# A change to a kernel

A Trainium2 kernel in raw Bass. Each change is traced through the code before it is run; then its result is given, and at the end why.

## The inputs

From the reference program:

~~~python
D_MODEL = 1024
BATCH = 1
SEQ = 256
DEPTH = 2
CHUNK = 64
PLE_DIM = 256
RMS_EPS = 1e-6
LRU_WIDTH = D_MODEL // 2
LRU_BLOCKS = 8
LRU_BLOCK = LRU_WIDTH // LRU_BLOCKS
CONV_WIDTH = 4
LRU_C = 8.0
ATT_HEADS = 8
ATT_HEAD_DIM = 64
ATT_WIDTH = ATT_HEADS * ATT_HEAD_DIM
IDX_HEADS = 8
IDX_DIM = 64
MAX_TOP_K = 256
Q_BLOCK = 128
N_BUCKETS = 32
MAX_DISTANCE = 128
EV_SPLIT = (LRU_WIDTH, LRU_WIDTH, ATT_WIDTH, ATT_WIDTH, ATT_WIDTH, IDX_HEADS * IDX_DIM, IDX_DIM, IDX_HEADS)
EV_IN = LRU_WIDTH * 2 + ATT_WIDTH * 3 + IDX_HEADS * IDX_DIM + IDX_DIM + IDX_HEADS
EV_OUT = LRU_WIDTH + ATT_WIDTH
RET_HEADS = 8
RET_QK_DIM = D_MODEL // RET_HEADS
RET_V_DIM = 2 * D_MODEL // RET_HEADS
RET_QK_WIDTH = RET_HEADS * RET_QK_DIM
RET_V_WIDTH = RET_HEADS * RET_V_DIM
OD_SPLIT = (RET_QK_WIDTH, RET_QK_WIDTH, RET_V_WIDTH, RET_V_WIDTH)
OD_IN = 2 * RET_QK_WIDTH + 2 * RET_V_WIDTH
ROPE_BASE = 10000.0
GN_EPS = 1e-5
N_GROUPS = 4
EXPERTS_PER_GROUP = 8
TOP_K_EXPERTS = 2
~~~

The reference program's inputs, by name, type and shape:

~~~text
x: float32 [1, 256, 1024]
p: float32 [2, 1, 256, 256]
rel_bias: float32 [32, 8]
mix_norm_g: float32 [2, 1024]
ffn_norm_g: float32 [2, 1024]
ple_norm_g: float32 [2, 1024]
ev_w_in: float32 [1, 1024, 3144]
ev_conv_w: float32 [1, 4, 512]
ev_conv_b: float32 [1, 512]
ev_lru_wa: float32 [1, 8, 64, 64]
ev_lru_ba: float32 [1, 512]
ev_lru_wx: float32 [1, 8, 64, 64]
ev_lru_bx: float32 [1, 512]
ev_lru_lambda: float32 [1, 512]
ev_q_norm_g: float32 [1, 64]
ev_k_norm_g: float32 [1, 64]
ev_w_out: float32 [1, 1024, 1024]
od_w_in: float32 [1, 1024, 6144]
od_gn_g: float32 [1, 2048]
od_w_out: float32 [1, 2048, 1024]
moe_w_group: float32 [2, 1024, 4]
moe_w_expert: float32 [2, 1024, 32]
moe_w_gate: float32 [2, 32, 1024, 512]
moe_w_up: float32 [2, 32, 1024, 512]
moe_w_down: float32 [2, 32, 512, 1024]
ple_w_up: float32 [2, 256, 1024]
ple_w_gate: float32 [2, 1024, 1024]
~~~

## The kernel

This version passes the check below. Parts that the changes do not touch are left out, as marked.

~~~python
from contextlib import ExitStack
import concourse.bass as bass
from concourse import mybir
ALU = mybir.AluOpType
ACT = mybir.ActivationFunctionType
F32 = mybir.dt.float32
I32 = mybir.dt.int32
BF16 = mybir.dt.bfloat16
AX = mybir.AxisListType.X
ds = bass.ds
P = 128
D = 1024
KD = D // P
S = 256
NT = S // P
BLK = 512
SLOT = KD * BLK
RING = 6
NSLOT = 10
# ... lines 20 to 28 left out
NE = 32
LAST = NE - 1
# ... lines 31 to 35 left out
TOK = 32
UNITS = S // TOK
QUARTERS = 4
QD = D // QUARTERS
# ... lines 40 to 43 left out
BANKS = 8
# ... lines 45 to 57 left out
        self.at, self.turn, used = {}, {}, [0] * (NSLOT + 1)
# ... lines 59 to 66 left out
    return e % DEPTH if kind != GATE or e < DEPTH else (e - 1) % DEPTH
def earlier(l, kind, j):
    apart = DEPTH if kind == GATE else LAST
# ... lines 70 to 77 stand in the diff
LAST_BANKS = {"rout_01": "yT3_0", "rout_10": "yT3_1"}
OUT_READS = "b", "d", "c", "b2", "c2"
OUT_JOBS = [{i: f"{w}_{i}" for i in "abcd"} | {f"{i}2": f"{r}_{n}" for i, n in (("a", "00"), ("b", "01"), ("c", "10"))}
            for w, r in (("out", "out"), ("last", "rout"))]
OUT_TILES = ((1, 2, 3, 7), (4, 5, 6, 8)), ((9, 10, 11, 12), (13, 14, 15, 16))
GATE_LAG, BACK_LAG = 1, 3
HEAD_STEPS = NH + BACK_LAG
def pe_jobs():
    jobs = []
# ... lines 87 to 94 stand in the diff
    jobs += ["kn0", "kn1", "xa0", "xa1"] + [f"logit{t}_{c}" for t in range(NT) for c in range(4)]
    jobs += ["ga0", "ga1"] + [f"lru{m}" for m in range(4)] + ["v0"]
    jobs += ["probT00_0", "probT10_0", "probT11_0", "v1", "probT00_1", "probT10_1", "probT11_1", "pv0", "pv1"]
    jobs += [f"out_{i}" for i in ("a", "00", "b", "d", "c", "01", "10")] + ["gain0"]
    jobs += moe(0) + after(0) + first_tile
# ... lines 100 to 115 left out
def banks_of(jobs):
    fixed = {}
    for l in range(2):
# ... lines 119 to 122 left out
        fixed |= {f"mixT1_{i}{j}": 2 * i + j for i in range(2) for j in range(2)}
        fixed |= {f"acc{l}_{q}": q for q in range(QUARTERS)}
        fixed |= {f"out_{i}": b for b, i in enumerate(("00", "d", "10", "gain", "a", "01", "c", "b")) if i != "gain"}
        fixed |= {f"mixT0_{i}{j}": 2 * i + j for i in range(2) for j in range(2)} | {f"iq{i}": 4 + i for i in range(4)}
        fixed |= {"rstd": 0, "ikw": 1, "bias": 3, "gain0": 3, "rq0_0": 0, "rq1_0": 1, "rq0_1": 2, "rq1_1": 3}
        fixed |= {f"rg{c}_{i}": 4 + "abdc".index(i[0]) for c in range(4) for i in PRODUCTS}
# ... lines 129 to 136 stand in the diff
        if name in fixed:
            b = fixed[name]
        elif name in LAST_BANKS:
# ... lines 140 to 144 left out
        bank[name], turn[name] = b, used[b]
    return bank, turn
def trunk(nc, x, ple_norm_g, ev_w_in, ev_w_out, od_w_in, od_w_out, moe_w_gate, moe_w_up, moe_w_down, ple_w_up,
# ... lines 148 to 154 left out
    with ExitStack() as ctx:
        def sb(name, shape, dt=F32):
            return ctx.enter_context(nc.sbuf_tensor(name, shape, dt))
        def sem(name):
            return ctx.enter_context(nc.semaphore(name))
# ... lines 160 to 164 left out
        xT = sb("xT", [P, KD, S])
# ... lines 166 to 168 left out
        ident, before, ones, headmean = (cmain[:, i * P:(i + 1) * P] for i in range(4))
# ... lines 170 to 195 left out
        ps = ctx.enter_context(nc.psum_tensor("ps", [P, BANKS, 512], F32))
# ... lines 197 to 270 left out
        A11, A21, A12, A22 = (xT[:, HALF * i:HALF * i + HALF, t * P:(t + 1) * P] for i in range(2) for t in range(NT))
        ple = view(0, NT, D)
        sig = view(2 * D, 2 * NT, BLK)
        gate_part, gate_rest = (view(D + BLK * i, BLK, base=xn) for i in range(2))
        GS1, GS2, GS3, GS4 = (view((NSLOT - RING) * SLOT + BLK * i, HALF, P) for i in range(4))
        GT2, GT3 = (view(2 * SLOT + HALF * BLK * i, HALF, BLK) for i in range(2))
        def gate_quarters(l):
            return [held(loads.at[f"gate{l}_{i}"], HALF, D)[:, :, BLK * j:BLK * j + BLK] for i in range(2) for j in range(2)]
        def fourth_gate_tile(l):
            return held(0, HALF, BLK) if l else gate_quarters(0)[2]
# ... lines 281 to 293 left out
        shareT = view(o, S); o += 256
        yb = view(o, QD); o += 256
        landed = [sem(f"landed{i}") for i in range(NSLOT + 1)]
        weights_landed = [[sem(f"{w}_landed{j}") for w in ("gate", "up", "down")] for j in range(DEPTH)]
        spare_landed = sem("spare_landed")
        h_seeded, lent_landed, quarter_read = sem("h_seeded"), sem("lent_landed"), sem("quarter_read")
        gate_piece_landed = [sem(f"gate_piece_landed{i}") for i in range(4)]
# ... lines 301 to 314 left out
        stored, half_ready = sem("stored"), sem("half_ready")
# ... lines 316 to 320 left out
        xn_ready = sem("xn_ready")
        relu_ready, relu_used = sem("relu_ready"), sem("relu_used")
# ... lines 323 to 329 stand in the diff
        z_ready, az_ready = sem("z_ready"), sem("az_ready")
        gelu_in, gelu_tanh = sem("gelu_in"), sem("gelu_tanh")
# ... lines 332 to 342 left out
        picked_full, gu_full, share_full, y_full = (sem("picked_full"), sem("gu_full"), sem("share_full"), sem("y_full"))
        tanh_done, share_taken, y_taken = sem("tanh_done"), sem("share_taken"), sem("y_taken")
# ... lines 345 to 351 stand in the diff
        rot_parts, rot_ready = sem("rot_parts"), sem("rot_ready")
        inner_ready = sem("inner_ready")
        out_sums_ready, out_tiles_ready, out_parts_used = sem("out_sums_ready"), sem("out_tiles_ready"), sem("out_parts_used")
# ... lines 355 to 361 stand in the diff
            eng.wait_ge(bank_full[BANK[name]], TURN[name])
        def emptied(name, ins):
            ins.then_inc(bank_free[BANK[name]], 1)
        def taken(eng, name):
            eng.wait_ge(bank_free[BANK[name]], TURN[name])
        def units(l, e):
            return UNITS * (NE * l + 1) + e * UNITS
# ... lines 369 to 378 left out
            def sync(self):
                self.eng.wait_ge(self.sem, self.n)
# ... lines 381 to 404 left out
        def _(sync):
# ... lines 406 to 428 left out
            def expert_read(l, kind, e):
                sync.wait_ge(y_full if kind == DOWN else gu_full, units(l, e) + UNITS)
# ... lines 431 to 449 left out
            def last_halves(l, kind):
                k = (KF if kind == DOWN else KD) // 2
                dst = held(EXPERT_SLOTS[l][LAST % DEPTH][kind], *((KF, D) if kind == DOWN else (KD, BLK)))
                for i in range(2):
                    sync.dma_start(dst[:, i * k:(i + 1) * k, :], (eg, eu, ed)[kind][l][:, LAST, i * k:(i + 1) * k, :]).then_inc(
# ... lines 455 to 460 left out
            for i, landing in enumerate((iq_half_landed, landed[loads.at["iq"]])):
                ks = slice(HALF * i, HALF * i + HALF)
                sync.dma_start(dst[:, ks, :], src[:, ks, :]).then_inc(landing, 16)
# ... lines 464 to 481 left out
            for l in range(2):
# ... lines 483 to 504 left out
                sync.wait_ge(h_seeded, QUARTERS * (l + 1))
# ... lines 506 to 526 left out
                for kind in (UP, DOWN):
                    expert_read(l, kind, LAST - DEPTH)
                    last_halves(l, kind)
                for e in range(NE - DEPTH, NE):
                    for kind in range(3):
# ... lines 532 to 542 stand in the diff
            def begin(name):
                j = next_job[0]
                assert JOBS[j] == name, (JOBS[j], name)
# ... lines 546 to 551 left out
            def arrived(name):
                pe.wait_ge(landed[loads.at[name]], 16 * loads.turn[name])
                return name
            def transposes(name, sources, base=0):
                b = begin(name)
                for i, src in enumerate(sources):
                    ins = nc.tensor.transpose(b[:, i * P:(i + 1) * P], src, ident)
                end(name, ins)
# ... lines 560 to 577 left out
            def out_product(l, pair, i):
                B11, T1, B21, B22 = out_quarters(l, pair)
                A11, A21, A12, A22 = out_rows[l][pair]
                S1, S2, S3, S4 = out_sums[l][pair]
                T2, T3 = out_tiles[l][pair]
                lhs, rhs = {"a": (A11, B11), "a2": (A12, B21), "b": (S1, T1), "d": (S2, T2), "c": (S3, T3), "b2": (S4, B22),
# ... lines 584 to 592 left out
                half = HALF if l else HALF // 2
# ... lines 594 to 731 left out
            def moe(l):
# ... lines 733 to 778 left out
                def gather(ready, by):
                    if ready is not None:
                        pe.wait_ge(pick_ready, ready)
                    for t in range(NT):
                        for q in range(QUARTERS):
                            ins = nc.tensor.matmul(ps[TOK * q:TOK * q + TOK, 4, 0:QD], pick[:, t, :],
                                                   xn_t[:, t, q * QD:(q + 1) * QD], start=t == 0, stop=t == NT - 1)
                    ins.then_inc(picked_full, by)
# ... lines 787 to 822 left out
                def down(nn, j, by, peeled=None):
# ... lines 824 to 826 left out
                    for k in range(KF):
                        if peeled == LAST and k % (KF // 2) == 0:
                            pe.wait_ge(half_landed[1][k // (KF // 2)], 16 * (l + 1))
                        for q in range(QUARTERS):
                            ins = nc.tensor.matmul(ps[TOK * q:TOK * q + TOK, 7, 0:QD], hidT[:, k, :],
                                                   wd[:, k, q * QD:(q + 1) * QD], start=k == 0, stop=k == KF - 1)
                    ins.then_inc(y_full, by)
                def combine(by):
                    for t in range(NT):
                        for q in range(QUARTERS):
                            ins = nc.tensor.matmul(ps[:, q, t * QD:(t + 1) * QD], shareT[TOK * q:TOK * q + TOK, t * P:(t + 1) * P],
# ... lines 838 to 848 stand in the diff
                    down(n, j, UNITS, peeled)
                    pe.wait_ge(share_taken, u + UNITS)
# ... lines 851 to 856 stand in the diff
                        u = units(l, e)
                        gather(pick_units(l, e) + c, 1)
                        pe.wait_ge(xe_ready, u + c)
                        gate_up(n, j, 1, peeled)
# ... lines 861 to 867 left out
                    if peeled == 0:
                        pe.sem_inc(quarter_read, 2)
                def experts(one):
                    for e in range(EARLY):
                        one(e, (e // DEPTH, e // DEPTH), e % DEPTH, e)
                    with pe.Fori(0, (LAST - EARLY) // DEPTH) as it:
                        for j in range(DEPTH):
# ... lines 875 to 888 stand in the diff
                        if i in needs and ks[0] == 0:
# ... lines 890 to 912 stand in the diff
                            gate_product(i, range(2, HALF))
                        else:
                            gate_product(i)
# ... lines 916 to 922 left out
                for q in range(1, QUARTERS):
                    begin(f"acc{l}_{q}")
                    pe.sem_inc(bank_full[BANK[f"acc{l}_{q}"]], 1)
                pe.wait_ge(info_ready, l + 1)
                count = pe.value_load(most[0:1, l:l + 1], min_val=0, max_val=S)
                at = next_job[0]
                pe.br_cond(count < TOK + 1, on_true=f"narrow{l}", on_false=f"wide{l}")
                with nc.body(f"narrow{l}", valid_engines=[pe.engine]):
                    experts(step)
                    onward = pe.mark_branch_hint_location()
                    after()
                    pe.br(f"combined{l}").branch_hint(onward)
                with nc.body(f"wide{l}", valid_engines=[pe.engine]):
# ... lines 936 to 941 stand in the diff
            def first_rows(t):
                pe.wait_ge(xn_ready, NT + t + 1)
# ... lines 944 to 959 left out
            def products(m):
                arrived(SEVEN[m])
                B11, T1, B21, B22 = quarters(m)
                operands = {"a": (A11, B11), "c": (S3, T3), "b": (S1, T1), "d": (S2, T2), "a2": (A12, B21), "b2": (S4, B22),
                            "c2": (A22, T4)}
                tiles = {"c": 1, "b": 2, "d": 3, "c2": 4}
                for i in PRODUCTS:
# ... lines 967 to 970 left out
                    lhs, rhs = operands[i]
                    for k in range(HALF):
                        ins = nc.tensor.matmul(b, lhs[:, k, :], rhs[:, k, :], start=k == 0 and len(i) == 1, stop=k == HALF - 1,
                                               skip_group_check=True)
# ... lines 975 to 981 left out
            def rg_product(c, i):
                B11, T1, B21, B22 = rg_quarters(c)
                lhs, rhs = {"a": (A11, B11), "b": (S1, T1), "d": (S2, RT2), "c": (S3, B11), "a2": (A12, B21), "b2": (S4, B22),
# ... lines 985 to 989 left out
                for k in range(HALF):
                    ins = nc.tensor.matmul(b, lhs[:, k, :], rhs[:, k, :], start=k == 0 and len(i) == 1, stop=k == HALF - 1,
                                           skip_group_check=True)
# ... lines 993 to 1049 left out
        def _(act):
            a = Steps(act, act_step)
            sc = nc.scalar
# ... lines 1053 to 1061 left out
            def copy_out(name, dst, src, scale=1.0):
                full(act, name)
                emptied(name, sc.activation(dst, src, ACT.Copy, scale=scale))
# ... lines 1065 to 1138 left out
            sc.activation(gsq, gsq, ACT.Tanh, scale=GELU_C).then_inc(gelu_tanh, 1)
# ... lines 1140 to 1142 left out
            sc.activation(tz, thr, ACT.Tanh).then_inc(az_ready, 1)
            act.wait_ge(usq_ready, 1)
            sc.activation(tz, tz, ACT.Sqrt).then_inc(uroot_ready, 1)
            copy_out("v0", v_t[:, 0, :], bank("v0"))
            sc.activation(sp[:, 0, :], sp[:, 4, :], ACT.Exp, scale=-1.0).then_inc(exp_loaded, 1)
# ... lines 1148 to 1157 left out
            for s in (tanh_done, share_taken, y_taken):
                act.sem_inc(s, UNITS)
            def mixed(t):
                scaled_half(f"mixT1_{t}1", gmix[:, 1, :], t)
            def moe(l):
# ... lines 1163 to 1169 left out
                def seed(q):
                    sc.activation(ps[:, q, :].rearrange("p (t n) -> p t n", t=NT), h[:, :, q * QD:(q + 1) * QD],
                                  ACT.Copy).then_inc(h_seeded, 1)
# ... lines 1173 to 1180 left out
                sc.activation(ex, ex, ACT.Exp).then_inc(rexp_ready, 1)
                embedded(1, 1)
                act.wait_ge(info_ready, l + 1)
                def tanh(value, by):
                    act.wait_ge(gu_full, value)
                    sc.activation(th[0:2 * TOK].rearrange("p b n -> p (b n)"), ps[0:2 * TOK, 5, 0:2 * P], ACT.Tanh,
                                  scale=0.5).then_inc(tanh_done, by)
                def take_share(value, by):
                    act.wait_ge(share_full, value)
                    sc.activation(shareT, ps[:, 6, 0:S], ACT.Copy).then_inc(share_taken, by)
                def take_y(value, by):
                    act.wait_ge(y_full, value)
# ... lines 1193 to 1220 stand in the diff
                        sc.activation(own, own, ACT.Tanh, scale=0.5).then_inc(gate_tanh_ready, 1)
                    if n == 1 and l == 0:
                        norm(2, lambda t: (h_ready, NT * 2 + t + 1), (0,))
# ... lines 1224 to 1227 left out
            def turned_out(j):
                i, c = divmod(j, 2)
                for t in range(NT):
                    name = f"{ROTATED[j]}T_{t}"
                    copy_out(name, rkT[:, i, 4 * c:4 * c + 4, t * P:(t + 1) * P],
                             bank(name).rearrange("p (h s) -> p h s", h=4))
# ... lines 1234 to 1246 left out
            for c in range(4):
# ... lines 1248 to 1255 left out
                sc.activation(rota[:, 0, 0, :], rota[:, 0, 1, :], ACT.Tanh, scale=0.5).then_inc(gtanh_ready, 1)
                taken(act, f"rg{c}_c2")
                act.wait_ge(rg_corner, c + 1)
                sc.activation(rota[:, 1, 0, :], rota[:, 1, 1, :], ACT.Tanh, scale=0.5).then_inc(gtanh_ready, 1)
# ... lines 1260 to 1263 left out
        def _(dve):
# ... lines 1265 to 1279 left out
            def out_tile(l, pair, n):
                B11, T1, B21, B22 = out_quarters(l, pair)
# ... lines 1282 to 1285 left out
                ve.tensor_tensor(out, left, right, ALU.subtract).then_inc(out_tiles_ready, 1)
            def out_sum(l, pair, n):
                A11, A21, A12, A22 = out_rows[l][pair]
# ... lines 1289 to 1292 left out
                ve.tensor_tensor(out, left, right, ALU.subtract if n else ALU.add).then_inc(out_sums_ready, 1)
            def out_arrived(*names):
                for name in names:
                    dve.wait_ge(landed[loads.at[name]], 16 * loads.turn[name])
            def out_read_by(l, i):
                dve.wait_ge(out_read, len(OUT_READS) * l + OUT_READS.index(i) + 1)
# ... lines 1299 to 1505 left out
            def moe(l):
# ... lines 1507 to 1550 left out
                ve.tensor_tensor(ex[:, :, NG + 1:], allowed, top[:, :, 0:1].to_broadcast([P, NT, NE]),
                                 ALU.subtract).then_inc(rlog_ready, 1)
# ... lines 1553 to 1560 left out
                dve.sem_inc(info_ready, 1)
                taken(dve, f"count{l}")
                dve.sem_inc(rk_ready, 1)
                ve.tensor_tensor(pick, bc(iota[:, 1:1 + TOK], 1, [P, NT, TOK]),
                                 rk[:, 0, :, 0:1].to_broadcast([P, NT, TOK]), ALU.is_equal).then_inc(first_pick, 1)
# ... lines 1566 to 1580 left out
                def turn_picked(value, pick_value, turn, by):
                    dve.wait_ge(picked_full, pick_value)
                    ve.transpose(xe, ps[:, 4, 0:QD].rearrange("p (m k) -> p k m", k=KD)).then_inc(xturn_done, by)
# ... lines 1584 to 1602 left out
                def scaled():
                    for half in ("00", "01", "10", "11"):
                        taken(dve, f"up{l}_{half}")
                    dve.wait_ge(gu_full, units(l, DEPTH) + UNITS)
# ... lines 1607 to 1610 left out
                    ve.tensor_scalar(nrm[:, 2:4], nrm[:, 0:2], 1.0 / D, EPS, ALU.mult, ALU.add).then_inc(ple_ms_ready, 1)
                    dve.wait_ge(ple_rstd_ready, l + 1)
                    dve.wait_ge(pleg_loaded, 32 * (l + 1))
                    for n in range(2 * NT):
                        t, half = divmod(n, 2)
                        cols = slice(half * BLK, (half + 1) * BLK)
# ... lines 1617 to 1622 left out
                at = v.n
                with dve.If(count < TOK + 1):
                    turn_narrow(0)
                    weighed()
                    with dve.Fori(0, EARLY) as e:
                        hidden_narrow(e)
                        turn_narrow(e + 1)
                    scaled()
# ... lines 1631 to 1636 stand in the diff
                    weighed()
                    with dve.Fori(0, EARLY) as e:
                        with dve.Fori(1, UNITS + 1) as c:
                            turn_picked(units(l, e) + c, pick_units(l, e) + UNITS + c, done(l, e) + c, 1)
                            hidden(units(l, e) + c, 1)
                    scaled()
                    with dve.Fori(EARLY, NE) as e:
# ... lines 1644 to 1659 stand in the diff
                    ve.tensor_tensor(out, left, right, op).then_inc(gate_sums_ready, 1)
                def weight_part(out, left, right, after):
                    if after:
                        dve.wait_ge(gate_tiles_ready, 4 * l + after)
                    ve.tensor_tensor(out, left, right, ALU.subtract).then_inc(gate_tiles_ready, 1)
                def part_sum(out, other, job, last=True):
                    full(dve, f"gate{l}_{job}")
                    ins = ve.tensor_tensor(out, other, bank(f"gate{l}_{job}"), ALU.add)
                    if last:
                        emptied(f"gate{l}_{job}", ins)
                        dve.wait_ge(bank_free[BANK[f"gate{l}_{job}"]], TURN[f"gate{l}_{job}"])
                    else:
                        v(ins)
                        v.sync()
                def tanh_input(t, half, other, job):
                    part_sum(sig[:, 2 * t + half, :], other, job)
# ... lines 1676 to 1725 stand in the diff
                    part_sum(gate_rest, gate_part, "b")
                    tanh_input(0, 1, gate_rest, "b2")
                    gated(1)
                    next_rows(0)
                    part_sum(gate_part, gate_part, "c", False)
                    tanh_input(1, 1, gate_rest, "c")
                    mixed(0)
                    tanh_input(1, 0, gate_part, "c2")
                    gated(2)
                    gated(3)
                    next_rows(1)
                    mixed(1)
# ... lines 1738 to 1747 stand in the diff
                    gated(3)
            moe(0)
            def token_sums():
                ve.tensor_tensor(S1, A21, A22, ALU.add).then_inc(sums_ready, 1)
                ve.tensor_tensor(S3, A11, A21, ALU.subtract).then_inc(sums_ready, 1)
                dve.wait_ge(sums_ready, 2)
                ve.tensor_tensor(S2, S1, A11, ALU.subtract).then_inc(sums_ready, 1)
                dve.wait_ge(sums_ready, 3)
                ve.tensor_tensor(S4, A12, S2, ALU.subtract).then_inc(sums_ready, 1)
            def third_tile(m):
                dve.wait_ge(landed[loads.at[SEVEN[m]]], 16 * loads.turn[SEVEN[m]])
                B11, B12, B21, B22 = quarters(m)
                ve.tensor_tensor(T3, B22, B12, ALU.subtract).then_inc(tiles_ready, 1)
            def first_tile(m):
                B11, B12, B21, B22 = quarters(m)
                ve.tensor_tensor(B12, B12, B11, ALU.subtract).then_inc(tiles_ready, 1)
            def second_tile(m):
                B11, T1, B21, B22 = quarters(m)
                dve.wait_ge(tiles_ready, 4 * m + 2)
                ve.tensor_tensor(T2, B22, T1, ALU.subtract).then_inc(tiles_ready, 1)
            def fourth_tile(m):
                B11, T1, B21, B22 = quarters(m)
                dve.wait_ge(tiles_ready, 4 * m + 3)
                ve.tensor_tensor(T4, B21, T2, ALU.subtract).then_inc(tiles_ready, 1)
# ... lines 1772 to 1783 left out
            for c in range(2):
                for t in range(NT):
# ... lines 1786 to 1789 left out
                    dve.sem_inc(rot_parts, 1)
# ... lines 1791 to 1794 left out
            def rg_first(c):
                dve.wait_ge(landed[loads.at[f"rg{c}"]], 16 * loads.turn[f"rg{c}"])
                B11, B12, B21, B22 = rg_quarters(c)
                ve.tensor_tensor(B12, B12, B11, ALU.subtract).then_inc(rg_tiles, 1)
            def rg_second(c):
                B11, T1, B21, B22 = rg_quarters(c)
                dve.wait_ge(rg_tiles, 4 + 3 * c)
                ve.tensor_tensor(RT2, B22, T1, ALU.subtract).then_inc(rg_tiles, 1)
            def rg_third_and_fourth(c):
                B11, T1, B21, B22 = rg_quarters(c)
                dve.wait_ge(rg_tiles, 5 + 3 * c)
                full(dve, f"rg{c}_a")
                ve.tensor_tensor(B11, RT2, B11, ALU.subtract).then_inc(rg_tiles, 1)
                full(dve, f"rg{c}_b")
                ve.tensor_tensor(T1, B21, RT2, ALU.subtract).then_inc(rg_tiles, 1)
# ... lines 1810 to 1825 left out
            def gated_rows(c, t):
# ... lines 1827 to 1831 left out
                cols = ro[:, t, c * 512:(c + 1) * 512]
# ... lines 1833 to 2091 left out
    half = P // 2
# ... lines 2093 to 2136 left out
~~~

## The check

Each version is built for the chip and then run in the instruction-level simulator with its race detector on. The run must end, and the outputs must be finite and agree with the reference within bounds. A version can fail by a data race, a semaphore race, a deadlock, NaN or inf, wrong values, a read of memory that it has not written, or a refusal by the build. The simulator fills memory that was never written with NaN and refuses most reads of bytes that still belong to an earlier tile.

## Change 1, to the kernel above

~~~diff
--- before.py
+++ after.py
@@ -70,8 +70,10 @@
     return l * sum(ring_turn(kind, e) == j for e in range(NE) if e != apart)
 ROTATED = ("rq0", "rq1", "rk0", "rk1")
 PRODUCTS = "a", "c", "b", "d", "a2", "b2", "c2"
-GATE_ORDER = ("a", "a2", "b", "d", "b2", "c", "c2"), ("a", "b", "d", "c", "b2", "c2", "a2")
-GATE_PARTS = (((0, 0), (0, 1), (1, 1), (1, 0)), ((1, 1), (0, 1), (1, 0), (0, 0)))
+GATE_ORDER = ("a", "a2", "b", "d", "b2", "c", "c2"), ("a", "e", "b2", "b", "d", "c", "c2", "a2", "e2")
+GATE_SUMS = (1, 2, 3, 4), (1, 2, 4, 3)
+GATE_ENDS = ((0, BLK),), ((0, QD), (QD, BLK))
+GATE_PARTS = (((0, 0), (0, 1), (1, 1), (1, 0)), ((0, 1), (1, 1), (1, 0), (0, 0)))
 HALF = KD // 2
 RG_STEPS = ("a", "b", "d"), ("c", "a2", "b2", "c2")
 SEVEN = ("rk0", "rk1", "rv0", "rv1", "rv2", "rv3")
@@ -87,8 +89,7 @@
     xt = lambda w: [f"{w}_{c}" for c in range(4)]
     moe = lambda l: ([f"up{l}_00", f"ffnT{l}_00", f"ffnT{l}_01", f"route{l}_0", f"ffnT{l}_10", f"ffnT{l}_11", f"up{l}_01",
                       f"route{l}_1", f"up{l}_10", f"acc{l}_0", f"count{l}", f"up{l}_11"] + [f"acc{l}_{q}" for q in range(1, QUARTERS)])
-    after = lambda l: ([f"hT{l}_00", f"hT{l}_01", f"gate{l}_a", f"hT{l}_10", f"hT{l}_11"] +
-                       [f"gate{l}_{i}" for i in GATE_ORDER[l][1:]])
+    after = lambda l: [f"gate{l}_{i}" for i in GATE_ORDER[l]]
     first_tile = ["mixT1_00", "mixT1_01"]
     jobs += [f"mixT0_{t}{c}" for t in range(NT) for c in range(2)] + [f"iq{m}" for m in range(4)] + ["rstd", "ikw", "bias"]
     jobs += ["q0", "iwT"] + [f"dots{t}_{c}" for t in range(NT) for c in range(4)] + ["q1", "k0", "qn0", "qn1", "k1"]
@@ -129,8 +130,7 @@
         fixed |= {f"ret{i}": 0 for i in range(NH)} | {f"ro{i}": 1 + i % 2 for i in range(NH)}
         fixed |= {f"yT{c}_{t}": 0 if (c, t) == (3, 1) else 3 for c in range(4) for t in range(NT)}
         fixed |= {f"last_{i}": b for i, b in zip("abdc", (4, 6, 7, 1))} | {"rout_00": 5, "gain1": 2}
-        fixed |= {f"hT{l}_00": 4, f"hT{l}_01": 5, f"hT{l}_10": 7, f"hT{l}_11": 4}
-        fixed |= {f"gate{l}_{i}": b for i, b in (("a", 6), ("a2", 6), ("b", 7), ("d", 0), ("b2", 1), ("c", 2), ("c2", 3))}
+        fixed |= {f"gate{l}_{i}": b for i, b in (("a", 4), ("a2", 4), ("e", 5), ("e2", 5), ("b", 6), ("d", 0), ("b2", 1), ("c", 2), ("c2", 3))}
     bank, turn, used = {}, {}, [0] * BANKS
     following = 0
     for name in jobs:
@@ -323,7 +323,6 @@
         mask_ready, bias_masked = sem("mask_ready"), sem("bias_masked")
         qstd_ready, qk_normed, eps_ready = sem("qstd_ready"), sem("qk_normed"), sem("eps_ready")
         exp_loaded = sem("exp_loaded")
-        bank_read = sem("bank_read")
         lamexp_ready, lamabs_ready = sem("lamexp_ready"), sem("lamabs_ready")
         pads_zero = sem("pads_zero")
         conv_ready = sem("conv_ready")
@@ -345,7 +344,9 @@
         xturn_done, xe_ready, gated_done, hid_done, hidT_ready = (sem("xturn_done"), sem("xe_ready"), sem("gated_done"),
                                                                   sem("hid_done"), sem("hidT_ready"))
         combined = sem("combined")
-        sum_left, sum_right = sem("sum_left"), sem("sum_right")
+        early_out, early_turned, early_taken = sem("early_out"), sem("early_turned"), sem("early_taken")
+        turned_sum, turned_added = sem("turned_sum"), sem("turned_added")
+        rows_out = sem("rows_out")
         ple_scaled = sem("ple_scaled")
         gate_sums_ready, gate_tiles_ready = sem("gate_sums_ready"), sem("gate_tiles_ready")
         gate_sum_ready, gate_tanh_ready = sem("gate_sum_ready"), sem("gate_tanh_ready")
@@ -355,7 +356,6 @@
         sums_ready, tiles_ready, values_ready = sem("sums_ready"), sem("tiles_ready"), sem("values_ready")
         gn_ready, gn_root = sem("gn_ready"), sem("gn_root")
         gtanh_ready, ret_y_ready = sem("gtanh_ready"), sem("ret_y_ready")
-        ro_ready = sem("ro_ready")
         def bank(name):
             return ps[:, BANK[name], :]
         def full(eng, name):
@@ -532,11 +532,12 @@
                         holder[EXPERT_SLOTS[l][ring_turn(kind, e)][kind]] = expert_read, l, kind, e
             for name, _ in loads.plain[2]:
                 plain(name)
-            for n, (t, half) in enumerate(GATE_PARTS[1]):
-                cols = slice(half * BLK, (half + 1) * BLK)
+            stores = [(t, half * BLK + lo, half * BLK + hi) for t, half in GATE_PARTS[1]
+                      for lo, hi in (GATE_ENDS[1] if (t, half) == (0, 0) else ((0, BLK),))]
+            for n, (t, lo, hi) in enumerate(stores):
                 sync.wait_ge(half_ready, n + 1)
-                sync.dma_start(out[0, t * P:(t + 1) * P, cols], h[:, t, cols]).then_inc(stored, 16)
-            sync.wait_ge(stored, 32 * NT)
+                sync.dma_start(out[0, t * P:(t + 1) * P, lo:hi], h[:, t, lo:hi]).then_inc(stored, 16)
+            sync.wait_ge(stored, 16 * len(stores))
         @block.tensor
         def _(pe):
             next_job = [0]
@@ -838,11 +839,32 @@
                                                    yb[TOK * q:TOK * q + TOK, :], start=False, stop=True,
                                                    skip_group_check=True)
                     ins.then_inc(combined, by)
+                def turn_early_sums():
+                    for t in range(NT):
+                        for c in range(2):
+                            pe.wait_ge(early_out, 2 * NT * (l + 1))
+                            pe.wait_ge(early_taken, 2 * NT * l + 2 * t)
+                            for i in range(4):
+                                k = 4 * c + i
+                                ins = nc.tensor.transpose(ps[:, 6 + c, i * P:(i + 1) * P], h[:, t, k * P:(k + 1) * P], ident)
+                            ins.then_inc(early_turned, 1)
+                def combine_turned():
+                    for c in range(2):
+                        for q in range(QUARTERS):
+                            ins = nc.tensor.matmul(ps[:, 4 + q, c * S:(c + 1) * S], yb[TOK * q:TOK * q + TOK, c * P:(c + 1) * P],
+                                                   shareT[TOK * q:TOK * q + TOK, :], start=True, stop=True)
+                    ins.then_inc(turned_sum, 1)
                 def step(e, n, j, peeled=None):
                     u, p = units(l, e), pick_units(l, e)
+                    if peeled == LAST:
+                        turn_early_sums()
                     pe.wait_ge(xe_ready, u + UNITS)
                     gate_up(n, j, UNITS, peeled)
-                    gather(p + 2 * UNITS, UNITS)
+                    if peeled == LAST:
+                        pe.sem_inc(picked_full, UNITS)
+                        pe.wait_ge(early_taken, 2 * NT * (l + 1))
+                    else:
+                        gather(p + 2 * UNITS, UNITS)
                     pe.wait_ge(share_ready, done(l, e) + UNITS)
                     turn_share(UNITS)
                     pe.wait_ge(hidT_ready, u + UNITS)
@@ -851,6 +873,8 @@
                     pe.wait_ge(y_taken, u + UNITS)
                     if peeled == 0:
                         pe.wait_ge(h_seeded, QUARTERS * (l + 1))
+                    if peeled == LAST:
+                        combine_turned()
                     combine(UNITS)
                 def chunks(e, n, j, peeled=None):
                     with pe.Fori(1, UNITS + 1) as c:
@@ -875,14 +899,22 @@
                             one(it * DEPTH + EARLY + j, (it + (EARLY - 1 + j) // DEPTH, it + (EARLY + j) // DEPTH),
                                 (EARLY + j) % DEPTH)
                     one(LAST, (LAST // DEPTH, LAST // DEPTH), LAST % DEPTH, LAST)
+                def turn_rows_out():
+                    pe.sem_inc(early_turned, 2 * NT)
+                    pe.wait_ge(rows_out, 2 * NT * (l + 1))
+                    for q in range(QUARTERS):
+                        for c in range(2):
+                            for t in range(NT):
+                                at = c * S + t * P
+                                k = 2 * q + c
+                                ins = nc.tensor.transpose(ps[:, 4 + q, at:at + P], h[:, t, k * P:(k + 1) * P], ident)
+                    ins.then_inc(turned_sum, 1)
                 def after():
-                    def turn_sums(t, c):
-                        pe.wait_ge((sum_left, sum_right)[c], NT * l + t + 1)
-                        transposes(f"hT{l}_{t}{c}", [h[:, t, k * P:(k + 1) * P] for k in range(4 * c, 4 * c + 4)])
                     B11, T1, B21, B22 = gate_quarters(l)
-                    operands = {"a": (A11, B11), "a2": (A12, B21), "b": (GS1, T1), "d": (GS2, GT2), "b2": (GS4, B22),
-                                "c": (GS3, GT3), "c2": (A22, fourth_gate_tile(l))}
-                    needs = {"b": (1, 1), "d": (2, 2), "b2": (4, 2), "c": (3, 3), "c2": (4, 4)}
+                    operands = {"a": (A11, B11), "a2": (A12, B21), "e": (A11, B11), "e2": (A12, B21), "b": (GS1, T1),
+                                "d": (GS2, GT2), "b2": (GS4, B22), "c": (GS3, GT3), "c2": (A22, fourth_gate_tile(l))}
+                    needs = {"b": (1, 1), "d": (2, 2), "b2": (GATE_SUMS[l].index(4) + 1, 0), "c": (GATE_SUMS[l].index(3) + 1, 3),
+                             "c2": (0, 4)}
                     def gate_product(i, ks=range(HALF)):
                         name = f"gate{l}_{i}"
                         b = bank(name) if ks[0] else begin(name)
@@ -890,23 +922,21 @@
                             pe.wait_ge(gate_sums_ready, 4 * l + needs[i][0])
                             pe.wait_ge(gate_tiles_ready, 4 * l + needs[i][1])
                         lhs, rhs = operands[i]
+                        cols = slice(*GATE_ENDS[l][i[0] == "e"]) if i[0] in "ae" else slice(0, BLK)
                         for k in ks:
-                            if i in ("a", "a2") and k % 2 == 0:
-                                pe.wait_ge(gate_piece_landed[2 * (i == "a2") + k // 2], 16 * (l + 1))
-                            ins = nc.tensor.matmul(b, lhs[:, k, :], rhs[:, k, :], start=k == 0 and i != "a2",
-                                                   stop=k == HALF - 1, skip_group_check=True)
+                            if i in ("a", "a2", "b2") and k % 2 == 0:
+                                pe.wait_ge(gate_piece_landed[2 * (i != "a") + k // 2], 16 * (l + 1))
+                            ins = nc.tensor.matmul(b[:, 0:cols.stop - cols.start], lhs[:, k, :], rhs[:, k, cols],
+                                                   start=k == 0 and i not in ("a2", "e2"), stop=k == HALF - 1,
+                                                   skip_group_check=True)
                         if ks[-1] == HALF - 1:
                             end(name, ins)
-                    for c in range(2):
-                        turn_sums(0, c)
-                    taken(pe, f"hT{l}_00")
-                    gate_product("a", range(2))
-                    for c in range(2):
-                        turn_sums(1, c)
-                    gate_product("a", range(2, HALF))
-                    for i in GATE_ORDER[l][1:]:
+                    pe.wait_ge(turned_added, 3 * l + 2)
+                    for i in GATE_ORDER[l]:
                         if i == "a2":
-                            taken(pe, f"hT{l}_01")
+                            pe.wait_ge(turned_added, 3 * l + 3)
+                        if i in ("b", "b2", "d", "c", "c2"):
+                            pe.wait_ge(rows_out, 2 * NT * (l + 1))
                         if (l, i) == (0, "c2"):
                             gate_product(i, range(2))
                             first_rows(0)
@@ -936,6 +966,7 @@
                     next_job[0] = at
                     pe.wait_ge(h_seeded, QUARTERS * (l + 1))
                     experts(chunks)
+                    turn_rows_out()
                     after()
                     pe.br(f"combined{l}")
                 nc.switch_bb(f"combined{l}")
@@ -1193,28 +1224,41 @@
                     sc.activation(yb, ps[:, 7, 0:QD], ACT.Copy).then_inc(y_taken, by)
                 count = act.value_load(most[0:1, l:l + 1], min_val=0, max_val=S)
                 with act.If(count < TOK + 1):
-                    with act.Fori(0, NE) as e:
+                    with act.Fori(0, LAST) as e:
                         for take in (tanh, take_share, take_y):
                             take(units(l, e) + UNITS, UNITS)
+                    for t in range(NT):
+                        act.wait_ge(combined, UNITS * (NE * l + LAST))
+                        sc.activation(h[:, t, BLK:D].rearrange("p (q n) -> p q n", q=2), ps[:, 2:4, t * QD:(t + 1) * QD],
+                                      ACT.Copy).then_inc(early_out, 1)
+                    for t in range(NT):
+                        act.wait_ge(early_turned, 2 * NT * l + 2 * t + 2)
+                        sc.activation(xT[:, 4:8, t * P:(t + 1) * P], ps[:, 7, :].rearrange("p (m s) -> p m s", m=4),
+                                      ACT.Copy).then_inc(early_taken, 1)
+                    for take in (tanh, take_share, take_y):
+                        take(units(l, LAST) + UNITS, UNITS)
                 with act.Else():
                     with act.Fori(0, NE) as e:
                         with act.Fori(1, UNITS + 1) as c:
                             for take in (tanh, take_share, take_y):
                                 take(units(l, e) + c, 1)
-                for t in range(NT):
-                    act.wait_ge(combined, UNITS * NE * (l + 1))
-                    sc.activation(h[:, t, BLK:D].rearrange("p (q n) -> p q n", q=2), ps[:, 2:4, t * QD:(t + 1) * QD],
-                                  ACT.Copy).then_inc(sum_right, 1)
-                for t in range(NT):
-                    copy_out(f"hT{l}_{t}1", xT[:, 4:8, t * P:(t + 1) * P], bank(f"hT{l}_{t}1").rearrange(
-                        "p (m s) -> p m s", m=4))
-                copy_out(f"gate{l}_a", gate_part, bank(f"gate{l}_a"))
+                    for compensated in (early_out, early_taken):
+                        act.sem_inc(compensated, NT)
+                act.wait_ge(combined, UNITS * NE * (l + 1))
+                for c in range(2):
+                    for t in range(NT):
+                        ins = sc.activation(h[:, t, c * BLK:c * BLK + BLK].rearrange("p (q n) -> p q n", q=2),
+                                            ps[:, 2 * c:2 * c + 2, t * QD:(t + 1) * QD], ACT.Copy).then_inc(rows_out, 1)
+                for i, (lo, hi) in zip("ae", GATE_ENDS[l]):
+                    copy_out(f"gate{l}_{i}", gate_part[:, lo:hi], bank(f"gate{l}_{i}")[:, 0:hi - lo])
                 made = 3 * l
                 for n, (t, half) in enumerate(GATE_PARTS[l]):
                     own = sig[:, 2 * t + half, :]
                     if (t, half) == (0, 0):
-                        full(act, f"gate{l}_a2")
-                        emptied(f"gate{l}_a2", sc.activation(own, bank(f"gate{l}_a2"), ACT.Tanh, scale=0.5))
+                        for i, (lo, hi) in zip(("a2", "e2"), GATE_ENDS[l]):
+                            full(act, f"gate{l}_{i}")
+                            emptied(f"gate{l}_{i}", sc.activation(own[:, lo:hi], bank(f"gate{l}_{i}")[:, 0:hi - lo], ACT.Tanh,
+                                                                  scale=0.5))
                     else:
                         made += 1
                         act.wait_ge(gate_sum_ready, made)
@@ -1631,6 +1675,14 @@
                     with dve.Fori(EARLY, NE - 1) as e:
                         hidden_narrow(e)
                         turn_narrow(e + 1)
+                    for t in range(NT):
+                        dve.wait_ge(combined, UNITS * (NE * l + LAST))
+                        ve.tensor_copy(h[:, t, 0:BLK].rearrange("p (q n) -> p q n", q=2),
+                                       ps[:, 0:2, t * QD:(t + 1) * QD]).then_inc(early_out, 1)
+                    for t in range(NT):
+                        dve.wait_ge(early_turned, 2 * NT * l + 2 * t + 1)
+                        ve.tensor_copy(xT[:, 0:4, t * P:(t + 1) * P],
+                                       ps[:, 6, :].rearrange("p (m s) -> p m s", m=4)).then_inc(early_taken, 1)
                     hidden_narrow(NE - 1)
                 with dve.Else():
                     v.n = at
@@ -1644,16 +1696,15 @@
                         with dve.Fori(1, UNITS + 1) as c:
                             turn_picked(units(l, e) + c, pick_units(l, e) + UNITS + c, done(l, e) + c, 1)
                             hidden(units(l, e) + c, 1)
+                    for compensated in (early_out, early_taken):
+                        dve.sem_inc(compensated, NT)
+                    v(ve.memset(xT[:, :, :], 0.0))
+                    v.sync()
                 B11, B12, B21, B22 = gate_quarters(l)
                 T1, GT4 = B12, fourth_gate_tile(l)
-                def sum_out(t):
-                    dve.wait_ge(combined, UNITS * NE * (l + 1))
-                    ve.tensor_copy(h[:, t, 0:BLK].rearrange("p (q n) -> p q n", q=2),
-                                   ps[:, 0:2, t * QD:(t + 1) * QD]).then_inc(sum_left, 1)
-                def turned_out(t):
-                    full(dve, f"hT{l}_{t}0")
-                    emptied(f"hT{l}_{t}0", ve.tensor_copy(xT[:, 0:4, t * P:(t + 1) * P],
-                                                          bank(f"hT{l}_{t}0").rearrange("p (m s) -> p m s", m=4)))
+                def add_turned(ks, cols):
+                    last = ps[:, 4:8, :].rearrange("p q (c s) -> p (q c) s", c=2)
+                    ve.tensor_tensor(xT[:, ks, cols], xT[:, ks, cols], last[:, ks, cols], ALU.add).then_inc(turned_added, 1)
                 def token_part(out, left, right, op, after):
                     if after:
                         dve.wait_ge(gate_sums_ready, 4 * l + after)
@@ -1676,50 +1727,56 @@
                     dve.sem_inc(gate_sum_ready, 1)
                 def gated(n):
                     t, half = GATE_PARTS[l][n]
-                    own, cols = sig[:, 2 * t + half, :], slice(half * BLK, (half + 1) * BLK)
-                    if (t, half) == (0, 0):
-                        taken(dve, f"gate{l}_a2")
-                    else:
-                        dve.wait_ge(gate_tanh_ready, 3 * l + n + l)
-                    v(ve.scalar_tensor_tensor(out=own, in0=own, scalar=1.0, in1=ple[:, t, cols], op0=ALU.add, op1=ALU.mult))
-                    v.sync()
-                    ins = ve.scalar_tensor_tensor(out=h[:, t, cols], in0=own, scalar=0.5, in1=h[:, t, cols],
-                                                  op0=ALU.mult, op1=ALU.add)
-                    if l == 1:
-                        ins.then_inc(half_ready, 1)
-                    else:
-                        v(ins)
+                    ends = GATE_ENDS[l] if (t, half) == (0, 0) else ((0, BLK),)
+                    for i, (lo, hi) in zip(("a2", "e2"), ends):
+                        own, cols = sig[:, 2 * t + half, lo:hi], slice(half * BLK + lo, half * BLK + hi)
+                        if (t, half) == (0, 0):
+                            taken(dve, f"gate{l}_{i}")
+                        else:
+                            dve.wait_ge(gate_tanh_ready, 3 * l + n + l)
+                        v(ve.scalar_tensor_tensor(out=own, in0=own, scalar=1.0, in1=ple[:, t, cols], op0=ALU.add, op1=ALU.mult))
+                        v.sync()
+                        ins = ve.scalar_tensor_tensor(out=h[:, t, cols], in0=own, scalar=0.5, in1=h[:, t, cols],
+                                                      op0=ALU.mult, op1=ALU.add)
+                        if l == 1:
+                            ins.then_inc(half_ready, 1)
+                        else:
+                            v(ins)
                 def next_rows(t):
                     v.sync()
                     dve.sem_inc(h_ready, 1)
                     normalise(2, t)
-                sum_out(0)
-                turned_out(0)
-                sum_out(1)
+                dve.wait_ge(turned_sum, l + 1)
+                dve.wait_ge(early_taken, 2 * NT * (l + 1))
+                add_turned(slice(0, HALF), slice(0, P))
+                add_turned(slice(0, HALF), slice(P, S))
+                add_turned(slice(HALF, KD), slice(0, S))
+                dve.wait_ge(turned_added, 3 * (l + 1))
+                if l:
+                    token_part(GS1, A21, A22, ALU.add, 0)
+                    token_part(GS2, GS1, A11, ALU.subtract, 1)
+                    token_part(GS4, A12, GS2, ALU.subtract, 2)
                 for i in range(2):
                     dve.wait_ge(gate_piece_landed[i], 16 * (l + 1))
                 weight_part(T1, B12, B11, 0)
-                turned_out(1)
-                for summed in (sum_left, sum_right):
-                    dve.wait_ge(summed, NT * (l + 1))
+                if l == 0:
+                    token_part(GS1, A21, A22, ALU.add, 0)
+                    token_part(GS2, GS1, A11, ALU.subtract, 1)
+                for i in range(2, 4):
+                    dve.wait_ge(gate_piece_landed[i], 16 * (l + 1))
+                weight_part(GT2, B22, T1, 1)
+                dve.wait_ge(rows_out, 2 * NT * (l + 1))
                 dve.sem_inc(h_ready, NT)
                 for q in range(QUARTERS):
                     dve.sem_inc(bank_free[BANK[f"acc{l}_{q}"]], 1)
-                for t in range(NT):
-                    for c in range(2):
-                        taken(dve, f"hT{l}_{t}{c}")
-                token_part(GS1, A21, A22, ALU.add, 0)
-                token_part(GS2, GS1, A11, ALU.subtract, 1)
-                for i in range(2, 4):
-                    dve.wait_ge(gate_piece_landed[i], 16 * (l + 1))
-                weight_part(GT2, B22, T1, 1)
                 token_part(GS3, A11, A21, ALU.subtract, 0)
                 weight_part(GT3, GT2, B11, 2)
-                token_part(GS4, A12, GS2, ALU.subtract, 2)
                 if l == 0:
+                    token_part(GS4, A12, GS2, ALU.subtract, 2)
                     full(dve, f"gate{l}_a2")
                 weight_part(GT4, B21, GT2, 2)
-                taken(dve, f"gate{l}_a")
+                for i, _ in zip("ae", GATE_ENDS[l]):
+                    taken(dve, f"gate{l}_{i}")
                 if l == 0:
                     gated(0)
                     part_sum(gate_part, gate_part, "d")
@@ -1738,10 +1795,10 @@
                 else:
                     part_sum(gate_part, gate_part, "d")
                     part_sum(gate_rest, gate_part, "b")
+                    tanh_input(0, 1, gate_rest, "b2")
+                    gated(0)
                     part_sum(gate_part, gate_part, "c", False)
                     tanh_input(1, 1, gate_rest, "c")
-                    gated(0)
-                    tanh_input(0, 1, gate_rest, "b2")
                     gated(1)
                     tanh_input(1, 0, gate_part, "c2")
                     gated(2)
~~~

### Trace

1. The hunks in order.
   - Lines 70 and 87: new `GATE_ORDER`, `GATE_SUMS`, `GATE_ENDS`, `GATE_PARTS`; the `hT` jobs go.
   - Line 129: gate banks become a/a2 4, e/e2 5, b 6, d 0, b2 1, c 2, c2 3.
   - Lines 323 to 355: `bank_read`, `sum_left`, `sum_right` and `ro_ready` go; `early_*`, `turned_*` and `rows_out` come.
   - Line 532: output stores, five instead of four.
   - Lines 838 to 936, TensorE: early transposes into banks 6 and 7, `combine_turned` into banks 4 to 7, `turn_rows_out` on the wide path, new gate product loop.
   - Line 1193, ScalarE: early copies, `rows_out` copies, a/e copies.
   - Lines 1631 and 1644, VectorE: early copies on the narrow branch; compensating increments and `v(ve.memset(xT[:, :, :], 0.0))` on the wide branch; `add_turned`.
   - Lines 1676 and 1738: split `gated`, reordered token and weight parts.

2. Early sums. Is the accumulator read before expert 30 is combined? Both engines wait `combined` at `UNITS * (NE * l + LAST)`, for l=0 8*31 = 248, which `combine(UNITS)` of e=30 supplies. VectorE reads banks 0 and 1, ScalarE 2 and 3. Four `early_out` increments arrive, and `turn_early_sums` waits for 4 before step 31 writes anything. The transposes give `early_turned` 1, 2, 3, 4 in the order t0c0, t0c1, t1c0, t1c1. VectorE waits 1 and 3, ScalarE 2 and 4. For t=1 TensorE waits `early_taken` 2; a second VectorE increment cannot substitute for ScalarE's first, since it needs `early_turned` 3. Banks 6 and 7 were released by the step-30 waits on `share_taken` and `y_taken`. Clean.

3. Replaced gather. `pe.sem_inc(picked_full, UNITS)` is a sequencer increment. Can it overtake the gather for expert 31? `pe.wait_ge(xe_ready, u + UNITS)` stands before it, and xe for 31 is made after `picked_full` was met. The gather dropped was for an expert 32 that VectorE never turns, as its loop ends at `turn_narrow(31)`. The order is closed.

4. `combine_turned`. For c=0, q=0..3 it writes banks 4..7, then the same banks at columns 256..511. Each bank sees row tile q only, which respects the Trainium skill's PSUM page rule that different row tiles must not write one bank at once. Contraction is 32 partitions, M=128, N=256. Banks 4 to 7 are free through `xe_ready`, `hidT_ready`, `share_taken` and `y_taken`. Nothing accumulates on the cleared bits. Feature block 2q+c matches `p (q c) s` in `add_turned`.

5. `add_turned`. Operands are one SBUF and one PSUM tensor, legal on VectorE. The first two adds read banks 4 and 5, the third banks 6 and 7. TensorE starts "a" (bank 4) at `turned_added` 3l+2, and "e" (bank 5) follows. "a" reads xT blocks 0..3, finished by then. "a2" of l=0 waits 3l+3, and its A12 is the third add's output. "b" in bank 6 needs `gate_sums_ready`, raised after VectorE's own wait on 3(l+1). Closed.

6. Gate sums and tiles. For l=0 the sums are issued GS1, GS2, GS3, GS4: c needs 3, b2 needs 4. For l=1 the order is GS1, GS2, GS4, GS3: b2 needs 3, c needs 4. Tiles are T1, GT2, GT3, GT4 in both. The b2 of l=1 reads B22 raw and waits pieces 2 and 3. Banks 0 to 3 are reused after `rows_out`, four increments a layer. Closed.

7. Outputs. For l=1 `gated` gives `half_ready` 1+1+1+2 = 5; the store list has (0,1), (1,1), (1,0) and two halves of (0,0), also 5, and the final wait is 80. `gated(0)` waits `gate_tanh_ready` 3+0+1 = 4, the first tanh of that layer after three in l=0. Closed.

8. Compensation across the branches. A wide layer supplies `early_out` and `early_taken` NT from each of two engines, 4 in all, and `early_turned` 4 from TensorE. A narrow layer supplies 4 of each. `turned_sum` rises by one on either path. These balance.

9. The step counter `v`. Does the new memset keep the two branches equal? `Steps.sync` is `self.eng.wait_ge(self.sem, self.n)`, where `n` is a trace-time count. The VectorE code sets `at = v.n` before the If and `v.n = at` at the start of the Else, so both bodies are counted from one base, and the code after the join uses the count that the Else leaves.
   - Narrow body: `turn_narrow(0)`, `weighed()`, the first Fori, `scaled()`, the second Fori, the new early copies, `hidden_narrow(NE - 1)`. The early copies carry `then_inc(early_out, 1)` and `then_inc(early_taken, 1)`, not `v`.
   - Wide body: `weighed()`, the Foris, `scaled()`, then `v(ve.memset(xT[:, :, :], 0.0))` and `v.sync()`.
   The shared helpers `weighed` and `scaled` add equally. A `v` in a helper run inside a Fori would be counted once and executed many times, so such helpers cannot carry steps. The bodies were therefore equal before; now the wide one counts one more.

10. Is the missing step supplied elsewhere on the narrow path? The two `compensated` loops touch `early_out` and `early_taken` only, and they stand in the wide body. No printed narrow line increments the step semaphore. The body of `Steps.__call__` is left out; the pairing with `sync` shows that it raises `n` along with the semaphore.

11. Consequence in numbers. Let the count be N at the end of a narrow body, N+1 at the end of the wide one. After the join of l=0, `gated(0)` issues its first `v(...)`, so `n` becomes at least N+2, then `v.sync()` waits for it. On a narrow run the semaphore has reached one less. Only VectorE's own later steps could raise it, and they sit behind the wait. `add_turned`, `token_part` and `weight_part` have their own semaphores and proceed, so the stop comes at the first `v.sync()` after the join. ScalarE and TensorE then wait for gate consumption and for `h_ready`. If the wide branch is taken the count is right and no stop occurs.

12. Which branch runs? The narrow one is taken when the largest expert load is below 33 tokens. With 256 tokens, two experts each and 32 experts the mean load is 16, so narrow is the likely path, though the data are not shown.

13. Weighing. Banks, tiles, stores and the early semaphores close. The single fault is the unmatched `v` step of the memset: VectorE hangs for certain on any layer that takes the narrow branch. The forecast is a deadlock; the remaining chance is that the run takes the wide branch in both layers or that the hidden step class balances it.

Verdict before the run: it deadlocks (chance of passing: 14 in 100).

### Result

The version deadlocked.

~~~text
DeadlockException: Deadlock detected!
simulate(): machine quiescent with 21 timeline(s) still parked — deadlock:
  core 0 I-1699: parked on SemWait { wait: SyncWait { sync_type: semaphore, id: 178, ant_name: Some("xn_ready"), wait_mode: sem_ge_imm, wait_value: Some(3), wait_reg: None }, receive_overhead_ns: 12 }
  core 0 I-209: parked on SemWait { wait: SyncWait { sync_type: semaphore, id: 137, ant_name: Some("bank_full2"), wait_mode: sem_ge_imm, wait_value: Some(13), wait_reg: None }, receive_overhead_ns: 0 }
  core 0 I-5400: parked on SemWait { wait: SyncWait { sync_type: semaphore, id: 237, ant_name: Some("gate_sum_ready"), wait_mode: sem_ge_imm, wait_value: Some(1), wait_reg: None }, receive_overhead_ns: 8 }
[cut]
~~~

## Trying a fix

Steps 9 to 11 found it. ScalarE's wait for gate_sum_ready 1 shows VectorE stopped before its first tanh_input; xn_ready 3 is TensorE in first_rows(0). bank_full2 13 is likely a waiter further downstream. The memset should signal through early_taken, which both branches balance.

~~~diff
--- before.py
+++ after.py
@@ -1697,8 +1697,7 @@
                             turn_picked(units(l, e) + c, pick_units(l, e) + UNITS + c, done(l, e) + c, 1)
                             hidden(units(l, e) + c, 1)
-                    for compensated in (early_out, early_taken):
-                        dve.sem_inc(compensated, NT)
-                    v(ve.memset(xT[:, :, :], 0.0))
-                    v.sync()
+                    dve.sem_inc(early_out, NT)
+                    dve.sem_inc(early_taken, NT - 1)
+                    ve.memset(xT[:, :, :], 0.0).then_inc(early_taken, 1)
                 B11, B12, B21, B22 = gate_quarters(l)
                 T1, GT4 = B12, fourth_gate_tile(l)
~~~

The wide branch no longer advances the step count past the narrow one's, so the narrow run meets its first step wait after the join. early_taken still gains two per engine, and the existing wait for 2 * NT * (l + 1) precedes add_turned, so the memset's completion stays covered. A hidden race in the early copies, the reordered tiles or the shared bank regions could now show; the traced counts make a pass more likely. Chance of passing: 80 in 100.

The patched version passed the check.

The run confirms that the stop came from the extra counted step. The narrow arm was likely the one taken, so the wide arm's memset and its new increment are probably unexercised, and the patched version was not run on a chip. The patch cures the fault and gives up nothing of the change: the memset stays, and its completion is waited for after the join. A matching counted step in the narrow body would also do.

## Why change 1 failed

A wait that needs an increment from an untaken branch is not met unless another increment makes up the count, while `n` is counted at build time whichever branch runs. That rule comes from the code: `at = v.n` and `v.n = at` give both bodies one base. Before the change no printed counted step stood in one body alone, and that version passed; the change put the memset's step in the `Else` alone. The Trainium skill's page on debugging hangs names unsatisfiable semaphore waits as a cause, so a chip would hang too (not run).

The trace in hindsight. The forecast was right, and step 9 decided it, by the real cause.

Step 11 is false in "ScalarE and TensorE then wait for gate consumption and for `h_ready`": the message has ScalarE waiting on `gate_sum_ready` and TensorE on `xn_ready`. ScalarE stopped before its `norm(2, ...)`, which is where it would wait on `h_ready`.

Steps 9 and 10 rested on the left-out body of `Steps.__call__` and the left-out helpers; the repair, which removes that step with its `v.sync()` and moves the increment, bears them out. Step 12 guessed the branch; the layer 0 stop makes narrow likely. The patched version passed, so the doubts closed in steps 2 to 8 raise nothing in the check on the branch that it took.

To carry over. When a change adds a counted step inside one arm of a runtime branch, compare the build-time count at the end of both arms with the increments that each arm really executes, because a wait after the join is built from one arm's count only.
